# A change to a kernel

A Trainium2 kernel in raw Bass for eight cores. Each change is traced through the code before it is run; then its result is given, and at the end why.

## The inputs

From the reference program:

~~~python
D_MODEL = 1024
BATCH = 4
SEQ = 4096
DEPTH = 4
DEC_BATCH = 8
DEC_SEQ = 32
PAST_LEN = 1024
CHUNK = 64
N_MIXERS = 2
N_SGU_LAYERS = (DEPTH + 1) // 2
N_CONV_LAYERS = DEPTH // 2
SGU_CHUNK = 128
SGU_HEADS = 4
D_SGU_FFN = 6 * D_MODEL
D_SGU = D_SGU_FFN // 2
SGU_HEAD_DIM = D_SGU // SGU_HEADS
CONV_WIDTH = 31
CONV_STATE = CONV_WIDTH - 1
D_FF = -(-8 * D_MODEL // (3 * 256)) * 256
RMS_EPS = 1e-6
LN_EPS = 1e-5
kernel_name = "streaming_gmlp_conformer_conv_hybrid"
def setup_inputs(seed: int = 0) -> dict:
    key = jax.random.key(seed)
    ks = jax.random.split(key, 32)
    f32 = jnp.float32
    def nrm(k, shape, scale):
        return jax.random.normal(k, shape, f32) * scale
    def gain(k, shape):
        return 1.0 + 0.02 * jax.random.normal(k, shape, f32)
    return {
        "x_prompt": nrm(ks[0], (BATCH, SEQ, D_MODEL), 1.0),
        "x_sample": nrm(ks[1], (DEC_BATCH, DEC_SEQ, D_MODEL), 1.0),
        "state_conv": nrm(ks[2], (N_CONV_LAYERS, DEC_BATCH, CONV_STATE, D_MODEL), 0.5),
        "norm_mix_g": gain(ks[3], (DEPTH, D_MODEL)),
        "norm_ffn_g": gain(ks[4], (DEPTH, D_MODEL)),
        "norm_final_g": gain(ks[5], (D_MODEL,)),
        "sgu_w_in": nrm(ks[6], (N_SGU_LAYERS, D_MODEL, D_SGU_FFN), D_MODEL ** -0.5),
        "sgu_b_in": nrm(ks[7], (N_SGU_LAYERS, D_SGU_FFN), 0.02),
        "sgu_ln_g": gain(ks[8], (N_SGU_LAYERS, D_SGU)),
        "sgu_ln_b": nrm(ks[9], (N_SGU_LAYERS, D_SGU), 0.02),
        "sgu_w_s": nrm(ks[10], (N_SGU_LAYERS, SGU_HEADS, SGU_CHUNK, SGU_CHUNK), 0.5 * SGU_CHUNK ** -0.5),
        "sgu_b_s": gain(ks[11], (N_SGU_LAYERS, SGU_HEADS, SGU_CHUNK)),
        "sgu_w_out": nrm(ks[12], (N_SGU_LAYERS, D_SGU, D_MODEL), D_SGU ** -0.5),
        "sgu_b_out": nrm(ks[13], (N_SGU_LAYERS, D_MODEL), 0.02),
        "conv_w_pw1": nrm(ks[14], (N_CONV_LAYERS, D_MODEL, 2 * D_MODEL), D_MODEL ** -0.5),
        "conv_b_pw1": nrm(ks[15], (N_CONV_LAYERS, 2 * D_MODEL), 0.02),
        "conv_w_dw": nrm(ks[16], (N_CONV_LAYERS, CONV_WIDTH, D_MODEL), CONV_WIDTH ** -0.5),
        "conv_b_dw": nrm(ks[17], (N_CONV_LAYERS, D_MODEL), 0.02),
        "conv_ln_g": gain(ks[18], (N_CONV_LAYERS, D_MODEL)),
        "conv_ln_b": nrm(ks[19], (N_CONV_LAYERS, D_MODEL), 0.02),
        "conv_w_pw2": nrm(ks[20], (N_CONV_LAYERS, D_MODEL, D_MODEL), D_MODEL ** -0.5),
        "conv_b_pw2": nrm(ks[21], (N_CONV_LAYERS, D_MODEL), 0.02),
        "ffn_w_gate": nrm(ks[22], (DEPTH, D_MODEL, D_FF), D_MODEL ** -0.5),
        "ffn_w_up": nrm(ks[23], (DEPTH, D_MODEL, D_FF), D_MODEL ** -0.5),
        "ffn_w_down": nrm(ks[24], (DEPTH, D_FF, D_MODEL), D_FF ** -0.5),
    }
~~~

## The kernel

This version passes the check below. Parts that the changes do not touch are left out, as marked.

~~~python
import numpy as np
from contextlib import ExitStack
import concourse.bass as bass
import concourse.mybir as mybir
from concourse.bass_utils import run_bass_kernel_spmd
F32 = mybir.dt.float32
BF16 = mybir.dt.bfloat16
AF = mybir.ActivationFunctionType
ALU = mybir.AluOpType
NCORES = 8
D = 1024
KC = 8
DEPTH = 4
DSGU = 3072
DFF = 2816
ST_COLS = [(0, 1152), (1152, 1088)]
T_ALL = 2240
MAIN1 = 1024
OWN = [(0, 2080), (2080, 4096)]
NT = [264, 288]
NO = [256, 280]
NTW = 9
# ... lines 23 to 27 left out
NUG = 8
# ... lines 29 to 35 left out
PP_COLS = _off
class Nothing:
    def then_inc(self, sem, n):
        return self
# ... lines 40 to 59 left out
    def wait_ge(self, sem, value):
        if self.raw is not None and self.seen.get(sem.name, 0) < value:
            self.seen[sem.name] = value
            self.raw.wait_ge(sem, value)
# ... lines 64 to 69 left out
    def tick(self, key):
        self.n += self.step
        self.value[key] = self.n
        return self.sem, self.step
    def at(self, key):
        return self.sem, self.value.get(key, 0)
    def last(self):
        return self.sem, self.n
def build_program():
    nc = bass.Bass("TRN2", target_bir_lowering=False)
    def din(name, shape):
        return nc.dram_tensor(name, list(shape), F32, kind="ExternalInput").ap()
    def dout(name, shape):
        return nc.dram_tensor(name, list(shape), F32, kind="ExternalOutput").ap()
    xT = din("xT", [128, KC, T_ALL])
    flag_d = din("flag", [128, 1])
    pastT = din("pastT", [128, 2, KC * 4, 8])
    pp_d = din("pp", [128, PP_COLS])
    mask_d = din("mask", [128, 128])
    same_d = din("same", [128, 128])
# ... lines 90 to 102 left out
    yT = dout("yT", [128, KC, 2112])
    convT = dout("convT", [128, 2, 2, KC, 30])
    vout = dout("vout", [2, 32, DSGU])
    d_in = nc.dram_tensor("glu_by_phase", [KC, 128, 4, max(NT)], BF16, kind="Internal").ap()
    d_out = nc.dram_tensor("conv_by_phase", [KC, 4, 128, max(NO)], F32, kind="Internal").ap()
    with ExitStack() as es:
        def sb(name, shape, dt):
            return es.enter_context(nc.sbuf_tensor(name, list(shape), dt))
        xA = sb("xA", [128, KC, 1152], F32)
        hA = sb("hA", [128, KC, 1152], BF16)
        BIG = sb("BIG", [128, 30720], BF16)
        AUX = sb("AUX", [128, 15872], BF16)
        RING = sb("RING", [128, NSLOT, SLOT], BF16)
        SQ = sb("SQ", [128, 2, KC, 384], BF16)
        FT = sb("FT", [128, 6, 384], F32)
        WSF = sb("WSF", [128, 4, 128], F32)
        WSM = sb("WSM", [128, 4, 128], BF16)
# ... lines 120 to 123 left out
        ONES = sb("ONES", [128, 128], BF16)
        PPS = sb("PPS", [128, PP_COLS], F32)
# ... lines 126 to 132 left out
        ps = es.enter_context(nc.psum_tensor("ps", [128, 8, 512], F32))
        VS = SQ[:].rearrange("p a k n -> p (a k n)")[:, 0:2 * DSGU].bitcast(F32)
        VN = BIG[:, 0:10 * DSGU].rearrange("p (c n) -> p c n", n=DSGU)
        A_ = BIG[:, 0:22 * 1152].rearrange("p (c n) -> p c n", n=1152)
        GST = [BIG[:, 0:KC * 4 * n].rearrange("p (c r n) -> p c r n", c=KC, r=4) for n in NT]
# ... lines 138 to 140 left out
        CC = [BIG[:, 9216:9216 + 2 * KC * 4 * n].bitcast(F32).rearrange("p (c n) -> p c n", c=KC) for n in NO]
        SQE = BIG[:, 27136:27136 + 3 * 1120].rearrange("p (c n) -> p c n", n=1120)
        SQL = SQ[:].rearrange("p a k n -> p (a k n)")[:, 0:5 * 1120].rearrange("p (c n) -> p c n", n=1120)
        YS = [AUX[:, 0:6144].bitcast(F32).rearrange("p (c n) -> p c n", n=384),
              AUX[:, 6144:12288].bitcast(F32).rearrange("p (c n) -> p c n", n=384),
              BIG[:, 0:6144].bitcast(F32).rearrange("p (c n) -> p c n", n=384)]
        UG = AUX[:, 0:NUG * 1152].rearrange("p (c n) -> p c n", n=1152)
        BV = AUX[:, 9216:9216 + 2 * DSGU].bitcast(F32)
        CB = BV.rearrange("p (c n) -> p c n", n=128)
        VT = AUX[:, 0:3 * 1024].bitcast(F32).rearrange("p (c n) -> p c n", n=512)
        GB = FT[:, 0:3, :].rearrange("p a n -> p (a n)")[:, 0:1024].rearrange("p (c n) -> p c n", n=512)
        RSB = WSF[:].rearrange("p h i -> p (h i)")
        CO = AUX[:, 0:4480].bitcast(F32).rearrange("p (b g n) -> p b g n", b=2, g=4)
        TW = AUX[:, 4480:4480 + NTW * 1152].rearrange("p (b d m) -> p b d m", b=NTW, d=9)
# ... lines 155 to 162 left out
        def count(name, step=1):
            return Count(nc, es, name, step)
        c_mm = count("mm_done")
        c_sq = count("squares")
        c_ln = count("log_ms")
        c_rstd = count("rstd")
        c_vg = count("v_gelu")
        c_ug = count("u_gelu")
        c_rs = count("rowsum_copied")
# ... lines 172 to 175 left out
        c_lna = count("ln_scalars_act")
        c_hc = count("conv_h")
        c_cst = count("constants")
        c_wsm = count("ws_masked")
        c_vb = count("v_biased")
        c_h = count("h")
# ... lines 182 to 191 left out
        c_gated = count("u_gated")
        c_padz = count("pad_zeroed")
        c_flag = count("glu_flagged")
        c_cs = count("conv_bf16")
# ... lines 196 to 210 stand in the diff
        d_bs = count("d_bs", 16)
        d_bv = [count("d_bv%d" % i, 16) for i in range(6)]
        d_gb = [count("d_gb0", 16), count("d_gb1", 16)]
        d_v = count("d_vout", 16)
# ... lines 215 to 221 stand in the diff
        load_no = {}
        load_parts = {}
        last_group = {}
        def bank(key):
            return group_no[key] % 8
        def tiles_of(st):
            T = ST_COLS[st][1]
# ... lines 229 to 263 left out
            SGU_ORDER.append(("wo", _hd))
        def wo_order(hd):
# ... lines 266 to 271 stand in the diff
            kind, layer = site
            if kind == "m":
                return ("f", layer)
            return ("m", layer + 1) if layer + 1 < DEPTH else ("z", DEPTH)
        def conv_cols(st, tt):
            first = ([0, 64, 160], [0, 96, 192])[st]
            return first[tt], (first + [NO[st]])[tt + 1] - first[tt]
# ... lines 279 to 284 left out
        LN_MEAN, LN_RSTD = (0, 1, 4), (2, 3, 5)
        def wait_x(e, st, site, m, tt):
            kind, layer = site
            if kind == "f":
                e.wait_ge(*c_x.at(("mix", st, layer, m, tt)))
# ... lines 290 to 296 stand in the diff
            if g - 8 in freed_by:
                e.wait_ge(*freed_by[g - 8])
            return g % 8
        def free_bank(key, where):
            freed_by[group_no[key]] = where
        def wait_weights(e, key, group):
            last_group[key] = group
            if key not in load_no:
                return None
            s = load_no[key] % NSLOT
            e.wait_ge(*d_ring[s].at(key))
            return s
        def pe_stats(e, st, site, tiles, tt):
            c0, n = tiles[tt]
            key = ("norm", st, site, tt)
            b = wait_bank(e, key)
            for kc in range(KC):
                e.wait_ge(*c_sq.at((st, site, tt, kc)))
                mm = e.matmul(ps[:, b, 0:n], lhsT=ONES[:, :], rhs=SQ[:, tt % 2, kc, 0:n],
                              start=(kc == 0), stop=(kc == KC - 1))
            mm.then_inc(*c_mm.tick(key))
        def ring_view(s, off, kc, n):
            return RING[:, s or 0, off:off + kc * n].rearrange("p (k n) -> p k n", n=n)
        def pe_sgu(e, st, layer, t_v, tiles):
# ... lines 321 to 341 stand in the diff
                elif what == "mix":
                    pe_mix(e, st, l, idx, tiles, chunks)
                else:
                    for m, tt in wo_order(idx):
                        if idx == 3 and tt > 0 and m == 3:
                            pe_stats(e, st, ("f", layer), tiles, tt - 1)
                        pe_wo(e, st, l, idx, tiles, m, tt)
        def pe_rowsum(e, st, l):
            key = ("rs", st, l)
            b = wait_bank(e, key)
            for hd in range(4):
                e.wait_ge(*c_wsm.at((st, l, hd)))
                mm = e.matmul(ps[:, b, hd * 128:(hd + 1) * 128], lhsT=ONES[:, :], rhs=WSM[:, hd, :],
                              start=True, stop=True)
            mm.then_inc(*c_mm.tick(key))
        def pe_u(e, st, l, dc, tiles):
            for tt, (c0, n) in enumerate(tiles):
# ... lines 359 to 363 left out
                for kc in range(KC):
                    mm = e.matmul(ps[:, b, 0:n], lhsT=w[:, kc, off:off + 128], rhs=hA[:, kc, c0:c0 + n],
                                  start=(kc == 0), stop=(kc == KC - 1))
                mm.then_inc(*c_mm.tick(key))
        def pe_mix(e, st, l, dc, tiles, chunks):
            hd = dc // 6
            for tt, (c0, n) in enumerate(tiles):
                key = ("mix", st, l, dc, tt)
                b = wait_bank(e, key)
                for off, ci, rows, i0, w in mix_parts(st, c0, n):
                    e.wait_ge(*c_vn.at((st, l, ci)))
                    mm = e.matmul(ps[:, b, off:off + w], lhsT=VN[0:rows, ci, dc * 128:(dc + 1) * 128],
                                  rhs=WSM[0:rows, hd, i0:i0 + w], start=True, stop=True)
                mm.then_inc(*c_mm.tick(key))
        def pe_wo(e, st, l, hd, tiles, m, tt):
# ... lines 379 to 384 left out
            for kc in range(6):
                dc = hd * 6 + kc
                e.wait_ge(*c_gated.at((st, l, dc, tt)))
                mm = e.matmul(ps[:, b, 0:n], lhsT=w[:, kc, off:off + 128], rhs=UG[:, dc % NUG, c0:c0 + n],
# ... lines 389 to 437 left out
        def pe_pw2(e, st, l, m, tt, kc, b, c0, n):
# ... lines 439 to 443 left out
            mm = e.matmul(ps[:, b, 0:n], lhsT=w[:, kc, off:off + 128], rhs=hA[:, kc, c0:c0 + n],
# ... lines 445 to 447 left out
        def pe_ln(e, st, l, tt, q, kc, b):
            t0, k = conv_cols(st, tt)
# ... lines 450 to 455 left out
            mm = e.matmul(ps[:, b, 0:4 * k].rearrange("p (q n) -> p q n", q=4), lhsT=ONES[:, :],
# ... lines 457 to 460 left out
        def pe_ffn(e, st, layer, tiles):
            site = ("f", layer)
            for mb in range(11):
                for tt, (c0, n) in enumerate(tiles):
                    for j in range(2):
                        if mb == 0 and tt == 0 and j == 1:
                            pe_stats(e, st, site, tiles, 2)
                        for half in range(2):
# ... lines 469 to 472 left out
                            for kc in range(KC):
                                e.wait_ge(*c_h.at((st, site, tt, kc)))
                                mm = e.matmul(ps[:, b, 0:n], lhsT=w[:, kc, j * 128:(j + 1) * 128],
                                              rhs=hA[:, kc, c0:c0 + n], start=(kc == 0), stop=(kc == KC - 1))
                            mm.then_inc(*c_mm.tick(key))
            for m, tt in DOWN_ORDER:
# ... lines 479 to 485 left out
                for kc in range(22):
                    e.wait_ge(*c_glu.at(("a", st, layer, kc, tt)))
                    mm = e.matmul(ps[:, b, 0:n], lhsT=w[:, kc, :], rhs=A_[:, kc, c0:c0 + n],
                                  start=(kc == 0), stop=(kc == 21))
                mm.then_inc(*c_mm.tick(key))
        def prog_pe(e):
# ... lines 492 to 499 stand in the diff
                        pe_sgu(e, st, layer, t_a, t_b)
                    else:
                        pe_conv(e, st, layer, t_a, t_b)
                    pe_ffn(e, st, layer, t_f)
                pe_stats(e, st, ("z", DEPTH), t_final, 2)
        def act_square(e, st, site, tiles, tt, kc):
# ... lines 506 to 511 stand in the diff
        def act_rstd(e, st, site, tiles, tt):
            c0, n = tiles[tt]
            key = ("norm", st, site, tt)
            e.wait_ge(*c_mm.at(key))
# ... lines 516 to 521 stand in the diff
            e.wait_ge(*c_ln.at((st, site, tt)))
            e.activation(out=FT[:, 2 + tt % 2, 0:n], in_=FT[:, tt % 2, 0:n], func=AF.Exp,
                         scale=-0.5).then_inc(*c_rstd.tick((st, site, tt)))
        def act_norm_by_tile(e, st, site, tiles, first=0, end=3):
            for tt in range(first, end):
                for kc in range(KC):
                    if tt > 0 and kc == 3:
                        act_rstd(e, st, site, tiles, tt - 1)
                    act_square(e, st, site, tiles, tt, kc)
            if end == 3:
                act_rstd(e, st, site, tiles, 2)
        def act_sgu(e, st, layer, t_v, tiles):
            l = layer // 2
            chunks = chunks_of(t_v, st)
# ... lines 536 to 557 stand in the diff
                             bias=EPS[0:rows, 1:2]).then_inc(*c_vln.tick((st, l, g)))
                e.wait_ge(*c_vln.at((st, l, g)))
                e.activation(out=SC[0:rows, 2, g0:g1], in_=SC[0:rows, 0, g0:g1], func=AF.Exp,
                             scale=-0.5).then_inc(*c_vrs.tick((st, l, g)))
            for dc in range(24):
                for tt, (c0, n) in enumerate(tiles):
                    key = ("u", st, l, dc, tt)
                    e.wait_ge(*c_mm.at(key))
                    if dc < NUG:
                        e.wait_ge(*c_vg.at(("v", st, l, 5, chunks[-1][0])))
                    else:
                        e.wait_ge(*c_mm.at(("wo", st, l, (dc - NUG) // 6, KC - 1, tt)))
                    e.activation(out=UG[:, dc % NUG, c0:c0 + n], in_=ps[:, bank(key), 0:n], func=AF.Gelu_apprx_tanh,
                                 bias=pcol("binu", l * 24 + dc)).then_inc(*c_ug.tick(key))
                    free_bank(key, c_ug.at(key))
            if st == 1:
                e.wait_ge(*d_v.at(l))
            act_norm_by_tile(e, st, ("f", layer), tiles)
        def act_conv(e, st, layer, tiles_c1, tiles):
            l = layer // 2
# ... lines 578 to 583 stand in the diff
                             func=AF.Copy).then_inc(*c_past.tick(("sample", st, l)))
            for m2 in range(4):
                for tt, (c0, n) in enumerate(tiles_c1):
                    for j in range(2):
                        m = m2 * 2 + j
                        key = ("pw1", st, l, m, tt, 1)
                        e.wait_ge(*c_mm.at(key))
# ... lines 591 to 593 left out
                        free_bank(key, c_gate.at(key))
            for gi in range(32):
                key = ("conv", st, l, gi)
                e.wait_ge(*c_mm.at(key))
                if gi >= 8:
                    e.wait_ge(*d_cw[gi // 4 % 2].at((st, l, gi // 4 - 2)))
# ... lines 600 to 617 stand in the diff
            act_norm_by_tile(e, st, ("f", layer), tiles, 1, 3)
        def wait_conv_out(e, st, l, kc):
            e.wait_ge(*d_co[kc % 2].at((st, l, kc)))
        def act_conv_square(e, st, l, kc):
            wait_conv_out(e, st, l, kc)
            e.activation(out=squares_of(kc)[:, 0:4 * NO[st]], in_=CC[st][:, kc, :],
                         func=AF.Square).then_inc(*c_sq.tick((st, ("ln", l), kc)))
        def act_ln_mean(e, st, l, tt):
            t0, k = conv_cols(st, tt)
            n = 4 * k
            key = ("ln", st, l, tt, 0)
            mean, rstd = FT[:, LN_MEAN[tt], 0:n], FT[:, LN_RSTD[tt], 0:n]
# ... lines 630 to 635 left out
        def act_ln_rstd(e, st, l, tt):
            t0, k = conv_cols(st, tt)
            rstd = FT[:, LN_RSTD[tt], 0:4 * k]
            e.wait_ge(*c_lnd.at((st, l, tt, "var")))
            e.activation(out=rstd, in_=rstd, func=AF.Ln, bias=EPS[:, 1:2]).then_inc(
                *c_lna.tick((st, l, tt, "log")))
            e.wait_ge(*c_lna.at((st, l, tt, "log")))
            e.activation(out=rstd, in_=rstd, func=AF.Exp, scale=-0.5).then_inc(
                *c_lna.tick((st, l, tt, "rstd")))
        def act_silu(e, st, l, tiles, tt):
            c0, n = tiles[tt]
            for kc in range(KC):
                e.wait_ge(*c_lnm.at((st, l, tt, kc)))
                for col, w, t0 in out_parts(st, tt, c0, n):
                    h = e.activation(out=hA[:, kc, col:col + w].rearrange("p (t q) -> p q t", q=4),
                                     in_=CC[st][:, kc, :].rearrange("p (q n) -> p q n", q=4)[:, :, t0:t0 + w // 4],
                                     func=AF.Silu, scale=pcol("clng", l * 8 + kc), bias=pcol("clnb", l * 8 + kc))
                h.then_inc(*c_hc.tick((st, l, kc, tt)))
        def act_ffn(e, st, layer, tiles):
# ... lines 655 to 670 left out
            act_rstd(e, st, site, tiles, 0)
            for kc in range(KC - 2):
                act_square(e, st, site, tiles, 2, kc)
            act_square(e, st, site, tiles, 1, 7)
            act_rstd(e, st, site, tiles, 1)
            act_square(e, st, site, tiles, 2, 6)
# ... lines 677 to 694 stand in the diff
                        act_sgu(e, st, layer, t_a, t_b)
                    else:
# ... lines 697 to 699 left out
        def dve_h(e, st, site, tiles, tt, kcs):
            kind, layer = site
            c0, n = tiles[tt]
            e.wait_ge(*c_rstd.at((st, site, tt)))
            if kind == "z" and st == 1:
                e.wait_ge(*d_cst[0].at(1))
                e.wait_ge(*d_cst[1].at(1))
            for kc in kcs:
                wait_x(e, st, site, kc, tt)
                e.scalar_tensor_tensor(
                    out=YS[tt][:, kc, 0:n] if kind == "z" else hA[:, kc, c0:c0 + n], in0=xA[:, kc, c0:c0 + n],
                    scalar=pcol(GAIN[kind], (layer % DEPTH) * KC + kc), in1=FT[:, 2 + tt % 2, 0:n],
                    op0=ALU.mult, op1=ALU.mult).then_inc(*c_h.tick((st, site, tt, kc)))
        def dve_sgu_first(e, st, l):
            e.wait_ge(*d_ws.at((st, l)))
            e.wait_ge(*d_const[1].at("mask"))
            if (st, l) != (0, 0):
                e.wait_ge(*c_mm.at(("mix", st if l else 0, 1 - l, 23, 2)))
            for hd in range(4):
                e.tensor_tensor(out=WSM[:, hd, :], in0=WSF[:, hd, :], in1=MASK[:],
                                op=ALU.mult).then_inc(*c_wsm.tick((st, l, hd)))
# ... lines 721 to 732 stand in the diff
                e.wait_ge(*d_bv[nb].at((st, l)))
                if g >= 3:
                    nb0, _, ci0 = groups[g - 3][0:3]
                    e.wait_ge(*c_vg.at(("v", st, l, nb0, ci0)))
                e.tensor_tensor(out=VT[0:rows, g % 3, :], in0=ps[0:rows, bank(key), :],
                                in1=BV[0:rows, nb * 512:(nb + 1) * 512], op=ALU.add).then_inc(*c_vb.tick(key))
# ... lines 739 to 744 stand in the diff
                e.wait_ge(*c_vrs.at((st, l, g)))
                e.scalar_tensor_tensor(out=SC[0:rows, 3, g0:g1], in0=MV[0:rows, g0:g1, 0], scalar=-1.0,
                                       in1=SC[0:rows, 2, g0:g1], op0=ALU.mult, op1=ALU.mult).then_inc(
                                           *c_vsc.tick((st, l, g, "shift")))
            for (ci, cc0, rows, tt) in chunks:
                e.wait_ge(*c_vsc.at((st, l, 0 if rows == 128 else 1, "shift")))
                e.tensor_scalar(out=VN[0:rows, ci, :], in0=VN[0:rows, ci, :] if ci < 9 else VS[0:32, :],
                                scalar1=SC[0:rows, 2, ci:ci + 1], scalar2=SC[0:rows, 3, ci:ci + 1],
                                op0=ALU.mult, op1=ALU.add).then_inc(*c_vn.tick((st, l, ci)))
# ... lines 754 to 795 left out
        def dve_v_stats(e, st, l, group):
            nb, i, ci, cc0, rows, tt = group
# ... lines 798 to 840 left out
        def dve_conv(e, st, layer, tiles_c1, tiles):
# ... lines 842 to 846 left out
            for m2 in range(4):
                for tt, (c0, n) in enumerate(tiles_c1):
                    for j in range(2):
# ... lines 850 to 856 left out
                        t0 = (c0 - 96) // 4 if st == 0 else 8 + c0 // 4
# ... lines 858 to 861 left out
                        if n > nm:
# ... lines 863 to 876 left out
                            last = e.scalar_tensor_tensor(
                                out=CST[:, m, 30:62], in0=ps[:, b, nm:nm + 32], scalar=pcol("bpw1", l * 16 + m),
                                in1=FT[:, f, nm:nm + 32], op0=ALU.add, op1=ALU.mult)
                        last.then_inc(*c_glu.tick(c_glu.n + 1))
                        c_glu.value[("pd", st, l, m, tt)] = c_glu.n
                        if n > nm:
                            c_glu.value[("pds", st, l, m)] = c_glu.n
# ... lines 884 to 889 stand in the diff
                        if st == 0 and tt == 2:
                            e.wait_ge(*c_glu.at(("pd", st, l, m, tt)))
                            e.tensor_copy(out=TAIL[:, l, 4 * m:4 * m + 4, :],
                                          in_=GST[st][:, m, :, 256:264]).then_inc(*c_tail.tick((st, l, m)))
                        if c_glu.n - glu0 <= NTW:
                            dve_conv_weights(e, st, l, c_glu.n - glu0 - 1)
            for gi in range(32):
                if gi + NTW < 32:
                    dve_conv_weights(e, st, l, gi + NTW)
                if gi % 4 == 3 and gi >= 11:
                    dve_conv_copy(e, st, l, gi // 4 - 2)
            dve_conv_copy(e, st, l, KC - 2)
            dve_conv_copy(e, st, l, KC - 1)
# ... lines 903 to 917 stand in the diff
                dve_h(e, st, ("f", layer), tiles, tt - 1, range(KC))
            dve_h(e, st, ("f", layer), tiles, 2, range(KC))
        def dve_conv_weights(e, st, l, gi):
            e.wait_ge(*d_wt.at((st, l)))
            if gi >= NTW:
                e.wait_ge(*c_mm.at(("conv", st, l, gi - NTW)))
# ... lines 924 to 941 left out
        def dve_ln_var(e, st, l, tt):
            t0, k = conv_cols(st, tt)
# ... lines 944 to 951 left out
        def dve_ln_sub(e, st, l, tt, kcs):
            t0, k = conv_cols(st, tt)
            mean = FT[:, LN_MEAN[tt], 0:4 * k].rearrange("p (q n) -> p q n", q=4)
            for kc in kcs:
                c = CC[st][:, kc, :].rearrange("p (q n) -> p q n", q=4)[:, :, t0:t0 + k]
                e.wait_ge(*c_sq.at((st, ("ln", l), kc)))
                e.wait_ge(*c_cs.at((st, l, kc)))
                e.wait_ge(*c_lna.at((st, l, tt, "mean")))
                e.tensor_tensor(out=c, in0=c, in1=mean, op=ALU.subtract).then_inc(*c_lns.tick((st, l, tt, kc)))
        def dve_ln_mul(e, st, l, tt, kcs):
            t0, k = conv_cols(st, tt)
# ... lines 963 to 972 stand in the diff
            for mb in range(11):
                for tt, (c0, n) in enumerate(tiles):
                    for j in range(2):
                        mc = mb * 2 + j
                        key = ("gu", st, layer, mc, tt, 1)
                        e.wait_ge(*c_mm.at(key))
# ... lines 979 to 1003 left out
            if layer == DEPTH - 1:
                e.wait_ge(*c_mm.at(("dn", st, layer, KC - 1, 2)))
            dve_h(e, st, site, tiles, 2, range(KC))
        def prog_dve(e):
            e.memset(ONES[:], 1.0)
            e.memset(EPS[:, 0:1], RMS_EPS)
            e.memset(EPS[:, 1:2], LN_EPS).then_inc(*c_cst.tick("ones"))
# ... lines 1011 to 1022 stand in the diff
                        dve_sgu(e, st, layer, t_a, t_b)
# ... lines 1024 to 1026 left out
        def ring_load(e, key, parts):
# ... lines 1028 to 1030 left out
            if r >= NSLOT:
                before = [k for k, i in load_no.items() if i == r - NSLOT][0]
                e.wait_ge(*c_mm.at(last_group.get(before)))
            off = 0
            for src in parts:
                k, n = src.shape
# ... lines 1037 to 1051 stand in the diff
                    l = layer // 2
                    if layer % 2 == 0:
                        for nb in range(6):
                            ring_load(e, ("wv", st, l, nb), [w_in[l, :, DSGU + nb * 512:DSGU + (nb + 1) * 512]])
# ... lines 1056 to 1062 left out
                    else:
                        if st + l > 0:
                            e.wait_ge(*c_tw.at((st if l else 0, 1 - l, 31)))
                        e.dma_start(out=WT[:], in_=wt_d[l]).then_inc(*d_wt.tick((st, l)))
                        for m2 in range(4):
                            ring_load(e, ("wp1", st, l, m2), [w_pw1[l, :, m2 * 256:(m2 + 1) * 256],
                                                              w_pw1[l, :, D + m2 * 256:D + (m2 + 1) * 256]])
# ... lines 1070 to 1077 stand in the diff
                        ring_load(e, ("wd", st, layer, m), [w_down[layer, :, m * 128:(m + 1) * 128]])
        def sp_sgu(e, st, l):
            layer = 2 * l
            first = (st, l) == (0, 0)
            ps_, pl_ = (st, 0) if l else (0, 1)
            if first:
                e.wait_ge(*c_cst.at("same"))
# ... lines 1085 to 1101 left out
            if st == 1:
# ... lines 1103 to 1112 left out
                e.dma_start(out=vout[l], in_=VS[0:32, :]).then_inc(*d_v.tick(l))
        def sp_bias(e, st, l, nb):
# ... lines 1115 to 1136 stand in the diff
            e.wait_ge(*d_cw[kc % 2].at((st, l, kc)))
            if kc >= 2:
                e.wait_ge(*d_co[kc % 2].at((st, l, kc - 2)))
            e.dma_start(out=CC[st][:, kc, :].rearrange("p (q n) -> p q n", q=4),
                        in_=d_out[kc, :, :, 0:NO[st]].rearrange("g (c q) n -> (g c) q n", q=4)).then_inc(
                            *d_co[kc % 2].tick((st, l, kc)))
        def sp_glu(e, st, l, kc):
            for tt in range(3):
                e.wait_ge(*c_glu.at(("pd", st, l, kc, tt)))
            e.wait_ge(*c_flag.at((st, l, kc, 0)))
            e.wait_ge(*c_padz.at((st, l)))
            e.wait_ge(*c_past.at(("prompt", st, l)))
# ... lines 1149 to 1159 stand in the diff
            e.dma_start(out=XT[st][:, kc, :, :],
# ... lines 1161 to 1191 stand in the diff
        for prog in programs:
            prog(Engine(None, ""))
# ... lines 1194 to 1220 left out
def kernel(x_prompt, x_sample, state_conv, norm_mix_g, norm_ffn_g, norm_final_g,
# ... lines 1222 to 1226 left out
    pp = np.zeros((128, PP_COLS), np.float32)
# ... lines 1228 to 1246 left out
    same = np.repeat(np.repeat(np.eye(32, dtype=np.float32), 4, axis=1), 4, axis=0)
# ... lines 1248 to 1276 left out
        xT = np.ascontiguousarray(cols.reshape(T_ALL, 8, 128).transpose(2, 1, 0))
# ... lines 1278 to 1308 left out
~~~

## The check

Each version is built for the chip and then run in the instruction-level simulator with its race detector on. The run must end, and the outputs must be finite and agree with the reference within bounds. A version can fail by a data race, a semaphore race, a deadlock, NaN or inf, wrong values, a read of memory that it has not written, or a refusal by the build. The simulator fills memory that was never written with NaN and refuses most reads of bytes that still belong to an earlier tile. The race detector takes semaphore waits and drains, with what follows from them, as order. Queue order serves between TensorE's matmuls and transposes, except in the row-tile case below; on another engine it does not order a compute instruction's write after an earlier compute instruction's read, whatever the distance. It also counts as data races, when nothing orders them, two engines on one PSUM bank and 32-partition quadrant, reads included; two matmuls from different row tiles of one tiling mode into one bank and quadrant; and two Pool instructions in which different Q7 cores both read or both write the same 16 partitions, the cores being counted from each operand's start partition. A wait on an engine's compute instruction covers its earlier compute instructions. Most reads of SBUF or PSUM bytes last written under another tensor's name are refused, padding included.

## Change 1, to the kernel above

~~~diff
--- before.py
+++ after.py
@@ -196,15 +196,14 @@
         c_tw = count("conv_weights")
         c_lnd = count("ln_scalars_dve")
         c_lns = count("ln_sub")
-        c_lnp = count("ln_sub_pool")
         c_lnm = count("ln_mul")
         d_const = [count("d_const%d" % i, 16) for i in range(5)]
-        d_x = {(tt, kc): count("d_x%d_%d" % (tt, kc), 16) for tt in range(3) for kc in range(KC)}
-        d_y = {(tt, kc): count("d_y%d_%d" % (tt, kc), 16) for tt in range(3) for kc in range(KC)}
+        d_x = {(tt, a): count("d_x%d_%d" % (tt, a), 16) for tt in range(3) for a in range(2)}
+        d_y = {(tt, a): count("d_y%d_%d" % (tt, a), 16) for tt in range(3) for a in range(2)}
         d_ring = [count("d_ring%d" % i, 16) for i in range(NSLOT)]
         d_wt = count("d_wt", 16)
         d_xi = [count("d_xi%d" % i, 16) for i in range(2)]
-        d_gi = count("d_glu_out", 16)
+        d_gi = [count("d_glu_out%d" % i, 16) for i in range(2)]
         d_cw = [count("d_conv_out%d" % i, 16) for i in range(2)]
         d_co = [count("d_co%d" % i, 16) for i in range(2)]
         d_ws = count("d_ws", 16)
@@ -215,7 +214,7 @@
         d_cst = [count("d_cst0", 16), count("d_cst1", 16)]
         every = [c_mm, c_sq, c_ln, c_rstd, c_vg, c_ug, c_rs, c_gate, c_past, c_tail, c_cc, c_lna,
                  c_hc, c_cst, c_wsm, c_vb, c_vln, c_vrs, c_h, c_glu, c_x, c_vst, c_vsc, c_vn, c_vs, c_cb, c_mixf,
-                 c_gated, c_padz, c_flag, c_cs, c_tw, c_lnd, c_lns, c_lnp, c_lnm, d_ws, d_bs, d_v, d_wt, d_gi] + d_cw + d_bv + d_xi + d_co \
+                 c_gated, c_padz, c_flag, c_cs, c_tw, c_lnd, c_lns, c_lnm, d_ws, d_bs, d_v, d_wt] + d_gi + d_cw + d_bv + d_xi + d_co \
             + d_const + d_ring + d_gb + d_cst + list(d_x.values()) + list(d_y.values())
         group_no = {}
         freed_by = {}
@@ -266,6 +265,13 @@
             if hd < 3:
                 return [(m, tt) for m in range(KC) for tt in range(3)]
             return [(m, tt) for tt in range(3) for m in range(KC)]
+        def v_order(l, chunks):
+            out = []
+            first = 2 if l == 0 else 0
+            for tt in range(3 if first else 0):
+                here = [c for c in chunks if c[3] == tt]
+                out += [(nb, nb * len(here) + i) + c for nb in range(first) for i, c in enumerate(here)]
+            return out + [(nb, i) + c for nb in range(first, 6) for i, c in enumerate(chunks)]
         def v_groups(st, chunks):
             return [(0, 0, 8, 128), (1, 8, 10, 32)] if st == 1 else [(0, chunks[0][0], 9, 128)]
         def next_site(site):
@@ -290,7 +296,7 @@
             elif layer > 0:
                 e.wait_ge(*c_x.at(("ffn", st, layer - 1, m, tt)))
             else:
-                e.wait_ge(*d_x[tt, m].at(st))
+                e.wait_ge(*d_x[tt, m // 4].at(st))
         def wait_bank(e, key):
             g = len(group_no)
             group_no[key] = g
@@ -321,21 +327,24 @@
             l = layer // 2
             site = ("m", layer)
             chunks = chunks_of(t_v, st)
-            for nb in range(6):
-                for i, (ci, cc0, rows, tt) in enumerate(chunks):
-                    if nb == 0 and i == 2:
-                        pe_stats(e, st, site, t_v, 2)
-                    key = ("v", st, l, nb, ci)
-                    b = wait_bank(e, key)
-                    s = wait_weights(e, ("wv", st, l, nb), key)
-                    wv = ring_view(s, 0, 8, 512)
-                    for kc in range(KC):
-                        e.wait_ge(*c_h.at((st, site, tt, kc)))
-                        mm = e.matmul(ps[0:rows, b, :], lhsT=hA[:, kc, cc0:cc0 + rows], rhs=wv[:, kc, :],
-                                      start=(kc == 0), stop=(kc == KC - 1))
-                    mm.then_inc(*c_mm.tick(key))
-                    if nb == 1 and i == 0:
-                        pe_rowsum(e, st, l)
+            if l == 0:
+                pe_stats(e, st, site, t_v, 0)
+            for nb, i, ci, cc0, rows, tt in v_order(l, chunks):
+                if l == 1 and nb == 0 and i == 2:
+                    pe_stats(e, st, site, t_v, 2)
+                key = ("v", st, l, nb, ci)
+                b = wait_bank(e, key)
+                s = wait_weights(e, ("wv", st, l, nb), key)
+                wv = ring_view(s, 0, 8, 512)
+                for kc in range(KC):
+                    e.wait_ge(*c_h.at((st, site, tt, kc)))
+                    mm = e.matmul(ps[0:rows, b, :], lhsT=hA[:, kc, cc0:cc0 + rows], rhs=wv[:, kc, :],
+                                  start=(kc == 0), stop=(kc == KC - 1))
+                mm.then_inc(*c_mm.tick(key))
+                if l == 0 and nb < 2 and tt < 2 and i == 3:
+                    pe_stats(e, st, site, t_v, tt + 1)
+                if nb == 2 and i == 0:
+                    pe_rowsum(e, st, l)
             for what, idx in SGU_ORDER:
                 if what == "u":
                     pe_u(e, st, l, idx, tiles)
@@ -492,8 +501,6 @@
             e.wait_ge(*c_cst.at("ones"))
             for st in range(NST):
                 plan, t_final = tiles_of(st)
-                pe_stats(e, st, ("m", 0), plan[0][0], 0)
-                pe_stats(e, st, ("m", 0), plan[0][0], 1)
                 for layer in range(DEPTH):
                     t_a, t_b, t_f = plan[layer]
                     if layer % 2 == 0:
@@ -506,6 +513,8 @@
             c0, n = tiles[tt]
             if tt == 2:
                 e.wait_ge(*c_mm.at(("norm", st, site, 0)))
+            if (st, site, tt) == (1, ("m", 0), 0):
+                e.wait_ge(*c_mm.at(("norm", 0, ("z", DEPTH), 2)))
             wait_x(e, st, site, kc, tt)
             e.activation(out=SQ[:, tt % 2, kc, 0:n], in_=xA[:, kc, c0:c0 + n],
                          func=AF.Square).then_inc(*c_sq.tick((st, site, tt, kc)))
@@ -516,6 +525,8 @@
             if tt == 2:
                 e.wait_ge(*c_rstd.at((st, site, 0)))
                 e.wait_ge(*c_h.at((st, site, 0, KC - 1)))
+            if (st, site, tt) == (1, ("m", 0), 0):
+                e.wait_ge(*c_h.at((0, ("z", DEPTH), 2, KC - 1)))
             e.activation(out=FT[:, tt % 2, 0:n], in_=ps[:, bank(key), 0:n], func=AF.Ln, scale=1.0 / D,
                          bias=EPS[:, 0:1]).then_inc(*c_ln.tick((st, site, tt)))
             free_bank(key, c_ln.at((st, site, tt)))
@@ -536,22 +547,30 @@
             if (st, l) == (1, 0):
                 for c in d_y.values():
                     e.wait_ge(*c.at(0))
-            for nb in range(6):
-                for i, (ci, cc0, rows, tt) in enumerate(chunks):
-                    key = ("v", st, l, nb, ci)
-                    if ci < 9:
-                        dst = VN[0:rows, ci, nb * 512:(nb + 1) * 512]
-                    else:
-                        dst = VS[0:32, nb * 512:(nb + 1) * 512]
-                    e.wait_ge(*c_vb.at(key))
-                    e.activation(out=dst, in_=VT[0:rows, (nb * len(chunks) + i) % 3, :],
-                                 func=AF.Gelu_apprx_tanh).then_inc(*c_vg.tick(key))
-                    if nb == 1 and i == 0:
-                        rs = ("rs", st, l)
-                        e.wait_ge(*c_mm.at(rs))
-                        e.wait_ge(*c_wsm.at((st, l, 3)))
-                        e.activation(out=RSB, in_=ps[:, bank(rs), :], func=AF.Copy).then_inc(*c_rs.tick(rs))
-                        free_bank(rs, c_rs.at(rs))
+            site = ("m", layer)
+            e.wait_ge(*d_const[0].at("pp"))
+            for g, (nb, i, ci, cc0, rows, tt) in enumerate(v_order(l, chunks)):
+                key = ("v", st, l, nb, ci)
+                if ci < 9:
+                    dst = VN[0:rows, ci, nb * 512:(nb + 1) * 512]
+                else:
+                    dst = VS[0:32, nb * 512:(nb + 1) * 512]
+                if l == 0 and nb < 2 and (tt, i) in ((0, 0), (1, 0)):
+                    for kc in range(KC):
+                        act_square(e, st, site, t_v, tt + 1, kc)
+                e.wait_ge(*c_vb.at(key))
+                if ci == 9:
+                    e.wait_ge(*c_mm.at(("norm", st, site, 2)))
+                e.activation(out=dst, in_=VT[0:rows, g % 3, :],
+                             func=AF.Gelu_apprx_tanh).then_inc(*c_vg.tick(key))
+                if l == 0 and nb < 2 and tt < 2 and i == 3:
+                    act_rstd(e, st, site, t_v, tt + 1)
+                if nb == 2 and i == 0:
+                    rs = ("rs", st, l)
+                    e.wait_ge(*c_mm.at(rs))
+                    e.wait_ge(*c_wsm.at((st, l, 3)))
+                    e.activation(out=RSB, in_=ps[:, bank(rs), :], func=AF.Copy).then_inc(*c_rs.tick(rs))
+                    free_bank(rs, c_rs.at(rs))
             for g, g0, g1, rows in v_groups(st, chunks):
                 e.wait_ge(*c_vsc.at((st, l, g1 - 1, "mv")))
                 e.activation(out=SC[0:rows, 0, g0:g1], in_=MV[0:rows, g0:g1, 1], func=AF.Ln,
@@ -578,6 +597,7 @@
             e.wait_ge(*c_mm.at(("dn", st, layer - 1, KC - 1, 2)))
             if st == 1:
                 e.wait_ge(*c_tail.at((0, l, KC - 1)))
+                e.wait_ge(*d_const[4].at("pastf"))
                 e.activation(out=GSTA[st][:, :, 0:8], in_=TAIL[:, l, :, :],
                              func=AF.Copy).then_inc(*c_past.tick(("prompt", st, l)))
                 e.activation(out=GSTA[st][:, :, 272:280], in_=PASTF[:, l, :, :],
@@ -600,18 +620,19 @@
                 e.activation(out=CO[:, gi // 4 % 2, gi % 4, 0:NO[st]], in_=ps[:, bank(key), 0:NO[st]], func=AF.Identity,
                              bias=pcol("bdwq", l * 32 + gi)).then_inc(*c_cc.tick((st, l, gi)))
                 free_bank(key, c_cc.at((st, l, gi)))
-                if gi % 4 == 3 and gi >= 11:
-                    act_conv_square(e, st, l, gi // 4 - 2)
+                if gi % 4 == 3 and gi >= 15:
+                    act_conv_square(e, st, l, gi // 4 - 3)
+            act_conv_square(e, st, l, KC - 3)
             act_conv_square(e, st, l, KC - 2)
             e.activation(out=SC[:, 1, 0:1], in_=EPS[:, 1:2], func=AF.Ln)
             act_conv_square(e, st, l, KC - 1)
             act_ln_mean(e, st, l, 0)
+            act_ln_rstd(e, st, l, 0)
             act_ln_mean(e, st, l, 1)
-            act_ln_rstd(e, st, l, 0)
+            act_ln_rstd(e, st, l, 1)
             act_ln_mean(e, st, l, 2)
-            act_ln_rstd(e, st, l, 1)
+            act_silu(e, st, l, tiles, 0)
             act_ln_rstd(e, st, l, 2)
-            act_silu(e, st, l, tiles, 0)
             act_silu(e, st, l, tiles, 1)
             act_norm_by_tile(e, st, ("f", layer), tiles, 0, 1)
             act_silu(e, st, l, tiles, 2)
@@ -677,18 +698,13 @@
             act_square(e, st, site, tiles, 2, 7)
             act_rstd(e, st, site, tiles, 2)
         def prog_act(e):
-            e.wait_ge(*c_cst.at("same"))
-            e.wait_ge(*d_const[0].at("pp"))
-            e.wait_ge(*d_const[4].at("pastf"))
+            e.wait_ge(*c_cst.at("ones"))
             for st in range(NST):
                 plan, t_final = tiles_of(st)
                 site, tiles = ("m", 0), plan[0][0]
-                for tt in range(3):
-                    for kc in range(KC):
-                        act_square(e, st, site, tiles, tt, kc)
-                    if tt > 0:
-                        act_rstd(e, st, site, tiles, tt - 1)
-                act_rstd(e, st, site, tiles, 2)
+                for kc in range(KC):
+                    act_square(e, st, site, tiles, 0, kc)
+                act_rstd(e, st, site, tiles, 0)
                 for layer in range(DEPTH):
                     t_a, t_b, t_f = plan[layer]
                     if layer % 2 == 0:
@@ -721,12 +737,14 @@
         def dve_sgu(e, st, layer, t_v, tiles):
             l = layer // 2
             chunks = chunks_of(t_v, st)
-            groups = [(nb, i) + c for nb in range(6) for i, c in enumerate(chunks)]
+            groups = v_order(l, chunks)
             if (st, l) == (1, 0):
                 for c in d_y.values():
                     e.wait_ge(*c.at(0))
             for g, (nb, i, ci, cc0, rows, tt) in enumerate(groups):
                 key = ("v", st, l, nb, ci)
+                if l == 0 and (nb, i) == (2, 0):
+                    dve_sgu_first(e, st, 0)
                 if i == 0 and nb in (3, 4):
                     dve_cb(e, st, l, nb - 3)
                 e.wait_ge(*c_mm.at(key))
@@ -739,6 +757,8 @@
                 free_bank(key, c_vb.at(key))
                 if g >= 2:
                     dve_v_stats(e, st, l, groups[g - 2])
+                if l == 0 and nb < 2 and tt < 2 and i == 3:
+                    dve_h(e, st, ("m", 0), t_v, tt + 1, range(KC))
             for group in groups[-2:]:
                 dve_v_stats(e, st, l, group)
             for g, g0, g1, rows in v_groups(st, chunks):
@@ -884,6 +904,7 @@
                         free_bank(key, c_glu.at(("pd", st, l, m, tt)))
                         if (st, l, tt) == (0, 0, 0):
                             e.wait_ge(*c_glu.at(("pd", st, l, m, tt)))
+                            e.wait_ge(*d_const[3].at("flag"))
                             e.tensor_scalar(out=GST[st][:, m, :, 0:8], in0=GST[st][:, m, :, 0:8],
                                             scalar1=FLAG[:, 0:1], scalar2=None, op0=ALU.mult).then_inc(
                                                 *c_flag.tick((st, l, m, tt)))
@@ -903,15 +924,19 @@
             dve_ln_var(e, st, l, 0)
             dve_ln_sub(e, st, l, 0, range(3))
             dve_ln_var(e, st, l, 1)
-            dve_ln_sub(e, st, l, 0, range(3, KC))
+            for m in range(KC):
+                dve_ln_mul(e, st, l, 0, (m,))
+                if m + 3 < KC:
+                    dve_ln_sub(e, st, l, 0, (m + 3,))
             dve_ln_var(e, st, l, 2)
-            dve_ln_mul(e, st, l, 0, range(KC))
             for m in range(KC):
                 dve_ln_sub(e, st, l, 1, (m,))
                 dve_ln_mul(e, st, l, 1, (m,))
             for m in range(KC):
                 dve_pw2(e, st, layer, tiles, m, 0)
-            dve_ln_mul(e, st, l, 2, range(KC))
+            for m in range(KC):
+                dve_ln_sub(e, st, l, 2, (m,))
+                dve_ln_mul(e, st, l, 2, (m,))
             for tt in (1, 2):
                 for m in range(KC):
                     dve_pw2(e, st, layer, tiles, m, tt)
@@ -963,10 +988,7 @@
             rstd = FT[:, LN_RSTD[tt], 0:4 * k].rearrange("p (q n) -> p q n", q=4)
             for kc in kcs:
                 c = CC[st][:, kc, :].rearrange("p (q n) -> p q n", q=4)[:, :, t0:t0 + k]
-                if tt < 2:
-                    e.wait_ge(*c_lns.at((st, l, tt, kc)))
-                else:
-                    e.wait_ge(*c_lnp.at((st, l, kc)))
+                e.wait_ge(*c_lns.at((st, l, tt, kc)))
                 e.wait_ge(*c_lna.at((st, l, tt, "rstd")))
                 e.tensor_tensor(out=c, in0=c, in1=rstd, op=ALU.mult).then_inc(*c_lnm.tick((st, l, tt, kc)))
         def dve_ffn(e, st, layer, tiles):
@@ -1011,12 +1033,9 @@
             e.wait_ge(*d_const[2].at("same"))
             e.tensor_copy(out=SAME[:], in_=WSF[:, 0, :]).then_inc(*c_cst.tick("same"))
             e.wait_ge(*d_const[0].at("pp"))
-            e.wait_ge(*d_const[3].at("flag"))
             for st in range(NST):
                 plan, t_final = tiles_of(st)
-                dve_sgu_first(e, st, 0)
-                for tt in range(3):
-                    dve_h(e, st, ("m", 0), plan[0][0], tt, range(KC))
+                dve_h(e, st, ("m", 0), plan[0][0], 0, range(KC))
                 for layer in range(DEPTH):
                     t_a, t_b, t_f = plan[layer]
                     if layer % 2 == 0:
@@ -1037,15 +1056,6 @@
                 e.dma_start(out=ring_view(s, off, k // 128, n),
                             in_=src.rearrange("(k p) n -> p k n", p=128)).then_inc(*d_ring[s].tick(key))
                 off += k // 128 * n
-        def pool_ln_sub(e, st, l):
-            t0, k = conv_cols(st, 2)
-            mean = FT[:, LN_MEAN[2], 0:4 * k].rearrange("p (q n) -> p q n", q=4)
-            for kc in range(KC):
-                c = CC[st][:, kc, :].rearrange("p (q n) -> p q n", q=4)[:, :, t0:t0 + k]
-                e.wait_ge(*c_sq.at((st, ("ln", l), kc)))
-                e.wait_ge(*c_cs.at((st, l, kc)))
-                e.wait_ge(*c_lna.at((st, l, 2, "mean")))
-                e.tensor_tensor(out=c, in0=c, in1=mean, op=ALU.subtract).then_inc(*c_lnp.tick((st, l, kc)))
         def prog_pool(e):
             for st in range(NST):
                 for layer in range(DEPTH):
@@ -1070,8 +1080,8 @@
                         for s in range(2):
                             ring_load(e, ("wp2", st, l, s), [w_pw2[l, :, s * 512:(s + 1) * 512]])
                     for mb in range(11):
-                        if layer % 2 == 1 and mb == 1:
-                            pool_ln_sub(e, st, l)
+                        if layer % 2 == 1 and mb == 0:
+                            e.wait_ge(*c_sq.at((st, ("ln", l), KC - 1)))
                         ring_load(e, ("wgu", st, layer, mb), [w_gate[layer, :, mb * 256:(mb + 1) * 256],
                                                               w_up[layer, :, mb * 256:(mb + 1) * 256]])
                     for m in range(KC):
@@ -1115,22 +1125,34 @@
             e.dma_start(out=BV[:, nb * 512:(nb + 1) * 512],
                         in_=binv_d[l, nb * 512:(nb + 1) * 512].partition_broadcast(128)).then_inc(
                             *d_bv[nb].tick((st, l)))
+        def sp_x(e, st, tt):
+            g0, T = ST_COLS[st]
+            c0, n = [(0, 384), (384, 384), (768, T - 768)][tt]
+            for a in range(2):
+                if st == 1:
+                    e.wait_ge(*c_h.at((0, ("z", DEPTH), tt, 4 * a + 3)))
+                    e.wait_ge(*c_sq.at((0, ("z", DEPTH), tt, 4 * a + 3)))
+                e.dma_start(out=xA[:, 4 * a:4 * a + 4, c0:c0 + n],
+                            in_=xT[:, 4 * a:4 * a + 4, g0 + c0:g0 + c0 + n]).then_inc(*d_x[tt, a].tick(st))
         def sp_conv_out(e, st, l):
-            for kc in range(4):
+            for kc in range(5):
                 sp_glu(e, st, l, kc)
-                sp_conv_in(e, st, l, kc)
+                if kc > 0:
+                    sp_conv_in(e, st, l, kc - 1)
             if st == 1:
                 e.wait_ge(*c_glu.at(("pd", st, l, KC - 1, 2)))
                 e.dma_start(out=convT[:, l, 0, :, :], in_=CST[:, :, 0:30]).then_inc(*d_cst[0].tick(l))
                 e.dma_start(out=convT[:, l, 1, :, :], in_=CST[:, :, 32:62]).then_inc(*d_cst[1].tick(l))
-            for kc in range(4, KC):
+            for kc in range(5, KC):
                 sp_glu(e, st, l, kc)
-                sp_conv_in(e, st, l, kc)
+                sp_conv_in(e, st, l, kc - 1)
             for kc in range(KC):
                 e.wait_ge(*c_cc.at((st, l, 4 * kc + 3)))
                 e.dma_start(out=d_out[kc, :, :, 0:NO[st]].rearrange("g p n -> p g n"),
                             in_=CO[:, kc % 2, :, 0:NO[st]]).then_inc(*d_cw[kc % 2].tick((st, l, kc)))
-                if kc > 0:
+                if kc == 0:
+                    sp_conv_in(e, st, l, KC - 1)
+                else:
                     sp_conv_back(e, st, l, kc - 1)
             sp_conv_back(e, st, l, KC - 1)
         def sp_conv_back(e, st, l, kc):
@@ -1149,11 +1171,12 @@
             e.wait_ge(*c_past.at(("sample", st, l)))
             if st == 1:
                 e.wait_ge(*c_glu.at(("pds", st, l, kc)))
-            if kc > 0:
-                e.wait_ge(*d_gi.at((st, l, kc - 1)))
-            e.dma_start(out=d_in[kc, :, :, 0:NT[st]], in_=GST[st][:, kc, :, :]).then_inc(*d_gi.tick((st, l, kc)))
+            if kc > 1:
+                e.wait_ge(*d_gi[kc % 2].at((st, l, kc - 2)))
+            e.dma_start(out=d_in[kc, :, :, 0:NT[st]],
+                        in_=GST[st][:, kc, :, :]).then_inc(*d_gi[kc % 2].tick((st, l, kc)))
         def sp_conv_in(e, st, l, kc):
-            e.wait_ge(*d_gi.at((st, l, kc)))
+            e.wait_ge(*d_gi[kc % 2].at((st, l, kc)))
             e.wait_ge(*c_tail.at((st, l, kc)))
             if kc >= 2:
                 e.wait_ge(*d_xi[kc % 2].at((st, l, kc - 2)))
@@ -1161,31 +1184,28 @@
                         in_=d_in[kc, :, :, 0:NT[st]].rearrange("(g c) r n -> (c r) g n", g=4)).then_inc(
                             *d_xi[kc % 2].tick((st, l, kc)))
         def prog_sp(e):
-            e.dma_start(out=PPS[:], in_=pp_d).then_inc(*d_const[0].tick("pp"))
+            for tt in range(3):
+                sp_x(e, 0, tt)
+                if tt == 0:
+                    e.dma_start(out=PPS[:], in_=pp_d).then_inc(*d_const[0].tick("pp"))
+                    e.dma_start(out=WSF[:, 0, 0:128], in_=same_d).then_inc(*d_const[2].tick("same"))
+                    sp_bias(e, 0, 0, 0)
             e.dma_start(out=MASK[:], in_=mask_d).then_inc(*d_const[1].tick("mask"))
-            e.dma_start(out=WSF[:, 0, :], in_=same_d).then_inc(*d_const[2].tick("same"))
             e.dma_start(out=FLAG[:], in_=flag_d).then_inc(*d_const[3].tick("flag"))
             e.dma_start(out=PASTF[:], in_=pastT).then_inc(*d_const[4].tick("pastf"))
             for st in range(NST):
-                g0, T = ST_COLS[st]
-                for tt, (c0, n) in enumerate([(0, 384), (384, 384), (768, T - 768)]):
-                    for kc in range(KC):
-                        if st == 1:
-                            e.wait_ge(*c_h.at((0, ("z", DEPTH), tt, kc)))
-                            e.wait_ge(*c_sq.at((0, ("z", DEPTH), tt, kc)))
-                        e.dma_start(out=xA[:, kc, c0:c0 + n], in_=xT[:, kc, g0 + c0:g0 + c0 + n]).then_inc(
-                            *d_x[tt, kc].tick(st))
-                    if (st, tt) == (0, 0):
-                        sp_bias(e, 0, 0, 0)
                 for l in range(2):
                     sp_sgu(e, st, l)
                     sp_conv_out(e, st, l)
                 _, t_final = tiles_of(st)
                 for tt, (c0, n) in enumerate(t_final):
                     o = c0 - 128 if st == 0 else MAIN1 + c0
-                    for kc in range(KC):
-                        e.wait_ge(*c_h.at((st, ("z", DEPTH), tt, kc)))
-                        e.dma_start(out=yT[:, kc, o:o + n], in_=YS[tt][:, kc, 0:n]).then_inc(*d_y[tt, kc].tick(st))
+                    for a in range(2):
+                        e.wait_ge(*c_h.at((st, ("z", DEPTH), tt, 4 * a + 3)))
+                        e.dma_start(out=yT[:, 4 * a:4 * a + 4, o:o + n],
+                                    in_=YS[tt][:, 4 * a:4 * a + 4, 0:n]).then_inc(*d_y[tt, a].tick(st))
+                    if st == 0:
+                        sp_x(e, 1, tt)
             for c in list(d_y.values()) + d_cst + [d_v]:
                 e.wait_ge(*c.last())
         programs = (prog_pe, prog_act, prog_dve, prog_pool, prog_sp)
~~~

### Trace

1. Hunks in order.
- Counters: `c_lnp` goes; `d_x`, `d_y` shrink from 24 to 6 each; `d_gi` becomes a pair.
- `v_order` added; `wait_x` indexes `m // 4`.
- `pe_sgu`: norm stats inside the v loop, rowsum at nb 2; `prog_pe` loses its stats.
- ACT: two guards for st 1 (SQ, FT), a new v loop, a `pastf` wait in `act_conv`, conv squares one channel block later, LN order, shorter prologue.
- DVE: `groups`, `dve_sgu_first` at (2,0), `dve_h` inside the loop, flag wait moved, LN tile 2 subtraction taken from Pool.
- Pool: `pool_ln_sub` goes, a `c_sq` wait comes at mb 0.
- SP: `sp_x`, glu/conv_in lag, halved x and y DMAs, x loads of st 1 between y stores.

2. `v_order` for l=0, st=0: nine chunks, three per tile. Tile 0 gives (nb,i) = (0,0),(0,1),(0,2),(1,3),(1,4),(1,5), then tiles 1 and 2 likewise, then nb 2 to 5 with i 0..8. That is 18 + 36 = 54 groups, each pair once. St=1 has ci 0..7 of 128 rows and 8, 9 of 32 (`v_groups`), so tile 2 has four chunks and its nb 0 uses i=3. Does that fire the stats line? `tt < 2` excludes it. For l=1, `first` is 0 and the old order results.

3. Can the interleave hang? PE: norm 0, v(0,0..2), v(1,3), norm 1. ACT: squares of tile 1 before the gelu of (0,0), and `act_rstd` for tile 1 after the gelu of (1,3). DVE adds (1,3), ticks `c_vb`, then `dve_h` for tile 1 waits `c_rstd`. ACT needs only `c_vb` of (1,3), already ticked, and norm 1, whose squares came three groups earlier. Tile 2 repeats this. Closed among these engines.

4. Buffers in the interleave. Tile 2 squares use SQ slot 0 and wait `c_mm` of norm 0. `act_rstd` of tile 2 reuses FT 0 and 2 and waits `c_h` of tile 0. VT uses `g % 3` on both engines, and DVE waits `c_vg` of `groups[g - 3][0:3]`, whose third item is ci. The norm bank is freed by `c_ln`, v banks by `c_vb`, so banks remain guarded whole.

5. VS covers all 6144 elements of SQ. ACT writes VS at ci 9, in tile 2 of nb 0. Could PE still be reading squares? `if ci == 9` waits norm 2, and norm 1 is earlier on PE. The Trainium skill says of the TensorE page that matmuls complete in program order, so slot 1 is covered.

6. Weights: wv0 and wv1 alternate over three tiles. `last_group` keeps the latest use, so a ring slot is reloaded only after tile 2's last group of that nb. `dve_sgu_first` at (2,0) runs before DVE waits v(2,0); PE does v(2,0), then rowsum on `c_wsm`. ACT copies it after the gelu of (2,0), before `dve_cb` at nb 3. No cycle. `dve_cb` writes CB over BV only from nb 3 on, after every add of nb 0 to 2.

7. Does DVE get `d_bv[1]` in time? It now needs nb 1 before `dve_h` of tile 1. `sp_bias(e, 0, 0, 0)` loads only nb 0; the rest stands in `sp_sgu`, lines 1085 to 1101, left out. A wait there on tile 2's `c_h` ahead of nb 1 would hang, and the reverse fault for GB over FT, a wait that named only an early v group, would be a data race. The deciding lines are left out; nothing printed shows either.

8. Prologue. ACT waits "ones", which follows both EPS memsets. `pcol` on ACT first appears after the `pp` wait in `act_sgu`. PASTF is read only under `st == 1`, where the wait now stands. FLAG is waited just before its printed read; PPS is waited on DVE before the first `dve_h`. MASK is waited in `dve_sgu_first`. `WSF[:, 0, 0:128]` is the same 128 columns.

9. x and y halves. `wait_x` with m=0..3 waits half 0, m=4..7 half 1. `sp_x(e, 1, tt)` waits `c_h` and `c_sq` of kc 4a+3 of the z site, and kc rises inside a tile on both engines. Is tile tt of z the same column range as load tile tt? It matters now, since later z tiles are still open. `conv_cols` for st 0 splits at 0, 64, 160, 256 quarters: widths 256, 384, 384 from column 128, so 384 and 768 are the borders, matching the loads. The full z list is left out, but these numbers agree. The second increment of each `d_x` follows z's reads, which follow the first wait.

10. Change of st. SQ slot 0 of (1, m0, 0) waits norm z 2; slot 1 is covered by the same wait. FT 0 and 2 wait `c_h` of z 2, kc 7. hA of tile 0 is overwritten after DVE waited the layer 3 `dn` group for z 2. VT and VN over YS wait all `d_y` at 0, now six counters of 16 each. The y stores need only z results, so no cycle.

11. d_gi. SP order: glu 0, glu 1, in 0, glu 2, in 1 ... glu 7, in 6, `c_cc` of gi 3, write of d_out 0, in 7. glu 2 waits `d_gi[0]` for block 0; in 7 waits `d_gi[1]` for block 7. Each semaphore has one DMA in flight, so partial increments cannot mix. gi 0..3 need only block 0, so in 7 is reached. `c_tail` still stands before each in.

12. LN. ACT: mean 0, rstd 0, mean 1, rstd 1, mean 2, silu 0, rstd 2, silu 1. DVE: var 0, sub 0 (0..2), var 1, mul/sub of tile 0, var 2, tile 1, pw2 tile 0, tile 2. rstd 0 needs var 0, which needs mean 0. Mul 0 needs rstd 0. Var 2 needs mean 2, which follows rstd 1, which needs var 1. Silu 0 needs mul 0, before var 2. No cycle. `dve_ln_sub` ticks `c_lns` with tt=2, and mul waits that key. The `tensor_tensor` on fp32 SBUF is legal on DVE.

13. Conv squares: block 0 after gi 15, block 4 after gi 31, then 5, 6, 7. `d_co` waits remain. PE's place for `pe_ln` among the convs is left out, lines 389 to 437; if it asked for block kc before conv 4kc+15 PE would hang, which no printed line shows. Pool's wait for square 7 stands after the wp2 loads, and convs need no wgu weights, so it passes.

14. Weighing: no printed line opens a fault. The riskiest new access is the x load of st 1 into xA between y stores, closed by the `c_h` and `c_sq` waits of the same tile in `sp_x`. The residual risk is a hang at the unseen `sp_sgu` or `pe_ln` order. The forecast is a pass.

Verdict before the run: it passes the check (chance of passing: 73 in 100).

### Result

The version passed the check. It also gave the right result on a Trainium2 chip.

## Why change 1 passed

A near version failed with a data race:

~~~text
RaceCondition: Single-core race (core 0)
WRITE(FT) without proper synchronization with prior op READ(FT) which is DVE instruction #1683, but this WRITE is only synchronized with DVE instructions through #1671.
Prior Instruction I-37073 : DVE TensorScalarPtr out=[dt.float32@BIG_set+2688:[[15360, 128], [1, 384]]] in=[dt.float32@xA_set+8832:[[9216, 128], [1, 384]], dt.float32@PPS_set+71:[[376, 128], [1, 1]], dt.float32@FT_set+768:[[2304, 128], [1, 384]]] op0=AluOpType.mult reverse0=False op1=AluOpType.mult reverse1=False apply_transpose=False is_tensor_scalar_addr=False is_scalar_tensor_tensor=True is_tensor_tensor_scan=False negate_second_output=False  update:S[h]++1
[cut]
~~~

From that version to this one:

~~~diff
--- before.py
+++ after.py
@@ -514,4 +514,6 @@
             if tt == 2:
                 e.wait_ge(*c_mm.at(("norm", st, site, 0)))
+            if (st, site, tt) == (1, ("m", 0), 0):
+                e.wait_ge(*c_mm.at(("norm", 0, ("z", DEPTH), 2)))
             wait_x(e, st, site, kc, tt)
             e.activation(out=SQ[:, tt % 2, kc, 0:n], in_=xA[:, kc, c0:c0 + n],
@@ -524,4 +526,6 @@
                 e.wait_ge(*c_rstd.at((st, site, 0)))
                 e.wait_ge(*c_h.at((st, site, 0, KC - 1)))
+            if (st, site, tt) == (1, ("m", 0), 0):
+                e.wait_ge(*c_h.at((0, ("z", DEPTH), 2, KC - 1)))
             e.activation(out=FT[:, tt % 2, 0:n], in_=ps[:, bank(key), 0:n], func=AF.Ln, scale=1.0 / D,
                          bias=EPS[:, 0:1]).then_inc(*c_ln.tick((st, site, tt)))
~~~

The most fragile place is the change of `st`. Before, SP issued every x load of `st` 1 after all y stores, and the last of those waited `c_h` of `("z", DEPTH)`, tile 2, kc 7. ACT's `d_x` wait therefore also covered DVE's last read of FT. Now `sp_x(e, 1, tt)` follows only the y stores of tiles 0 to `tt`, so x tile 0 can arrive while DVE still works on z tile 2.

The near version's prior instruction fits exactly. `xA_set+8832` is 7 × 1152 + 768, `BIG_set+2688` is 7 × 384, and `FT_set+768` is slot 2: `dve_h` of z tile 2, kc 7. The message does not name the writer. It is likely ACT's `Exp` into `FT[:, 2 + tt % 2, 0:n]` for `(1, ("m", 0), 0)`. The wait added in `act_rstd`, `c_h.at((0, ("z", DEPTH), 2, KC - 1))`, orders it behind that read. DVE reaches the read before its own `st` 1 work, so no cycle forms.

The wait added in `act_square` adds little: ACT's `act_rstd` for z tile 2 already waited the same norm matmul. A version with only one of the two waits was not run.

The deciding rule comes from the message and the code: an overwrite on another engine needs a wait that reaches the last read.

The trace in hindsight. The forecast was right. Step 10 decided it: "FT 0 and 2 wait `c_h` of z 2, kc 7" is the line whose absence raced. Step 14 ranked the x load into xA as riskiest, but the demonstrated hazard was FT.

Step 2 is false in "each pair once": for `st` 0, (0,0) occurs three times, once per tile; it is (nb, ci) that occurs once.

Steps 7 and 13 rested on left-out lines of `sp_sgu` and PE's `pe_ln` order. The pass settles that neither hangs, and step 9's doubt about z tile borders; `xA_set+8832` also puts z tile 2 at column 768.

To carry over. When loads for the next pass are moved ahead of the last stores of the previous one, list every scratch buffer the next pass overwrites and check that a wait still reaches its last reader, since the old load order may have been the only cover.
